# A change to a kernel

A Trainium2 kernel in raw Bass. Each change is traced through the code before it is run; then its result is given, and at the end why.

## The inputs

From the reference program:

~~~python
D_MODEL = 1024
BATCH = 1
SEQ = 2048
DEPTH = 1
F32 = jnp.float32
EPS = 1e-6
N_MEM = 256
D_MIX = D_MODEL
D_A = D_MIX // 4
D_B = D_MIX // 4
D_C = D_MIX // 4
D_D = D_MIX - D_A - D_B - D_C
HG_HEADS = 4
HG_DK = D_A // HG_HEADS
HG_DV = D_A // HG_HEADS
HG_CHUNK = 64
LRU_BLOCKS = 4
LRU_BW = D_B // LRU_BLOCKS
LRU_CONV = 4
LRU_C = 8.0
S5_GROUP = 16
S5_GROUPS = D_C // S5_GROUP
S5_STATE = 64
RW_HEADS = 4
RW_HD = D_D // RW_HEADS
RW_DECAY_LORA = 32
RW_A_LORA = 32
RW_G_LORA = 64
RW_LN_EPS = 64e-5
P_D = 3 * D_D + RW_DECAY_LORA + RW_A_LORA + RW_G_LORA
XA_HEADS = 4
XA_HD = D_MODEL // XA_HEADS
D_FF = 2816
FFN_CONV = 3
IN_SIZES = (D_A, D_A, D_A, D_A, D_B, D_B, D_C, P_D)
P_IN = sum(IN_SIZES)
IN_SPLITS = tuple(int(v) for v in np.cumsum(IN_SIZES)[:-1])
RW_SPLITS = tuple(int(v) for v in np.cumsum((D_D, D_D, D_D, RW_DECAY_LORA, RW_A_LORA, RW_G_LORA))[:-1])
kernel_name = 'hymba_style_hgrn2_rglru_s5_rwkv7_hybrid'
~~~

The reference program's inputs, by name, type and shape:

~~~text
x: float32 [1, 2048, 1024]
mem: float32 [1, 256, 1024]
lb_param: float32 [1, 256]
mix_norm: float32 [1, 1024]
w_in: float32 [1, 1024, 2688]
w_out: float32 [1, 1024, 1024]
hg_norm: float32 [1, 256]
lru_conv_w: float32 [1, 4, 256]
lru_conv_b: float32 [1, 256]
lru_wa: float32 [1, 4, 64, 64]
lru_ba: float32 [1, 4, 64]
lru_wx: float32 [1, 4, 64, 64]
lru_bx: float32 [1, 4, 64]
lru_lam: float32 [1, 4, 64]
lru_norm: float32 [1, 256]
s5_a_re: float32 [1, 16, 64]
s5_a_im: float32 [1, 16, 64]
s5_log_dt: float32 [1, 16]
s5_b_re: float32 [1, 16, 64, 16]
s5_b_im: float32 [1, 16, 64, 16]
s5_c_re: float32 [1, 16, 16, 64]
s5_c_im: float32 [1, 16, 16, 64]
s5_d: float32 [1, 256]
s5_w_glu: float32 [1, 256, 256]
s5_b_glu: float32 [1, 256]
s5_norm: float32 [1, 256]
rw_mu: float32 [1, 896]
rw_w0: float32 [1, 256]
rw_w_up: float32 [1, 32, 256]
rw_a0: float32 [1, 256]
rw_a_up: float32 [1, 32, 256]
rw_g_up: float32 [1, 64, 256]
rw_k_k: float32 [1, 256]
rw_k_a: float32 [1, 256]
rw_r_k: float32 [1, 4, 64]
rw_ln_g: float32 [1, 256]
rw_ln_b: float32 [1, 256]
xa_norm: float32 [1, 1024]
xa_mem_norm: float32 [1, 1024]
xa_wq: float32 [1, 1024, 1024]
xa_wkv: float32 [1, 1024, 2048]
xa_wo: float32 [1, 1024, 1024]
ffn_norm: float32 [1, 1024]
ffn_w_up: float32 [1, 1024, 5632]
ffn_conv_w: float32 [1, 3, 5632]
ffn_conv_b: float32 [1, 5632]
ffn_w_down: float32 [1, 2816, 1024]
final_norm: float32 [1024]
~~~

## The kernel

This version passes the check below. Parts that the changes do not touch are left out, as marked.

~~~python
from contextlib import ExitStack
import concourse.bass as bass
import numpy as np
from concourse import mybir
F32 = mybir.dt.float32
F32R = mybir.dt.float32r
I32 = mybir.dt.int32
ALU = mybir.AluOpType
ACT = mybir.ActivationFunctionType
AX_X = mybir.AxisListType.X
P = 128
SEQ, D_MODEL, N_MEM = 2048, 1024, 256
KT = D_MODEL // P
G2 = 2
TB = 512
NB = SEQ // TB
TC = 128
NCH = SEQ // TC
CB = TB // TC
EPS = 1e-6
RW_LN_EPS = 64e-5
LRU_C = 8.0
# ... lines 23 to 29 left out
FEATURES = (("lat", 20), ("k", 16), ("k", 17), ("r", 14), ("r", 15), ("v", 18), ("v", 19), ("bx", 10), ("bx", 11),
            ("by", 8), ("by", 9), ("f", 2), ("f", 3), ("q", 0), ("q", 1), ("g", 6), ("g", 7),
            ("a_v", 4), ("a_v", 5), ("c_u", 12), ("c_u", 13))
NF = len(FEATURES)
# ... lines 34 to 36 left out
class Signal:
    def __init__(self, sem, n=1, unit=1, seed=0):
        self.sem, self.n, self.unit, self.seed = sem, n, unit, seed
    def at(self, p, k=None, back=0):
        k = self.n if k is None else k + 1
        return self.sem, p * (self.n * self.unit) + ((self.seed - back) * self.n + k) * self.unit
    def seed_by(self, engine):
        engine.sem_inc(self.sem, self.seed * self.n * self.unit)
class Own:
    def __init__(self, engine, sem, p=0, n=0):
        self.engine, self.sem, self.p, self.n, self.k = engine, sem, p, n, 0
    def done(self, instruction, signal=None, k=0):
        if signal is None:
            instruction.then_inc(self.sem, 1)
            self.k += 1
            self.engine.wait_ge(self.sem, self.p * self.n + self.k)
        else:
            instruction.then_inc(signal.sem, 1)
            self.engine.wait_ge(*signal.at(self.p, k))
    def check(self):
        assert self.k == self.n, f"{self.k} instructions of its own in a pass, {self.n} were said"
def load_constants(nc, ctx, mixers, D):
    def sb(name, shape, dt=F32):
        return ctx.enter_context(nc.sbuf_tensor(name, shape, dt))
    def sem(name):
        return ctx.enter_context(nc.semaphore(name))
    n_prm = D["prm"].shape[1]
    prm = sb("prm_sb", [P, n_prm])
    cst = sb("cst", [P, 3 * P + TB])
    derived = sb("derived", [P, 8 * G2])
    masks = mixers.enter_context(nc.sbuf_tensor("masks_sb", [P, 2 * P + len(LEVELS) * HD], F32))
    lora = mixers.enter_context(nc.sbuf_tensor("lora_sb", [P, 6, P], F32))
    lru_w = mixers.enter_context(nc.sbuf_tensor("lru_w_sb", [P, 4, P], F32))
# ... lines 70 to 76 stand in the diff
        return prm[:, where[name] + t:where[name] + t + 1]
    def cols(name, n):
        return prm[:, where[name]:where[name] + n]
    def col_at(name, t):
        return prm[:, bass.ds(where[name] + t, 1)]
    C["col"], C["cols"], C["col_at"] = col, cols, col_at
# ... lines 83 to 116 stand in the diff
        def sb(name, shape, dt=F32):
            return mem.enter_context(nc.sbuf_tensor(name, shape, dt))
        def bank(name, shape):
            return mem.enter_context(nc.psum_tensor(name, shape, F32))
        def sig(name, n=1, unit=1, seed=0):
            return Signal(nc.alloc_semaphore(name), n, unit, seed)
# ... lines 123 to 129 stand in the diff
        z = sb("z", [P, Z_TILES, 1 + TB])
        z_last = sb("z_last", [P, 1])
        bx = sb("bx", [P, G2, LRU_TAPS - 1 + TB])
        T = {n: sb("t_" + n, [P, G2, TB]) for n in (
# ... lines 134 to 145 stand in the diff
        col, ident, headones, ones = C["col"], C["ident"], C["headones"], C["ones"]
# ... lines 147 to 157 stand in the diff
        z_mixed, lat_act, k_sq, ss_root, rk_ready = (sig("z_mixed", Z_TILES), sig("lat_act"), sig("k_sq", G2),
# ... lines 159 to 165 left out
        r_stored = sig("r_stored", G2, 16, 1)
# ... lines 167 to 188 stand in the diff
                    for a, name in enumerate(names):
                        for t in range(G2 if name != "r" else 0):
                            src = T["h" if name == "yb" else name][:, t]
# ... lines 192 to 194 left out
            def store(results):
                for out, src in results:
                    sp.dma_start(out, src).then_inc(stored.sem, 16)
            def store_last(p):
                at = bass.ds(p * CB, CB)
                def features(part, name, src):
                    for t in range(G2):
                        sp.dma_start(D[part][at, :, (SCAN if part == "scan" else LATE).index(name), t].rearrange("c p n -> p c n"),
                                     src[:, t].rearrange("p (c n) -> p c n", c=CB)).then_inc(stored.sem, 16)
                def tokens(name, src):
                    sp.dma_start(D[name][at].rearrange("c p n -> p c n"), src).then_inc(stored.sem, 16)
# ... lines 206 to 212 left out
                sp.wait_ge(*vaux_out.at(p, 3))
# ... lines 214 to 220 left out
                sp.wait_ge(*vaux_out.at(p, 5))
# ... lines 222 to 227 left out
                tokens("cu", tok[:, :, G2 * P:])
# ... lines 229 to 245 stand in the diff
                        sp.wait_ge(*z_mixed.at(p, 4))
                        sp.sem_inc(s1_hold, 1)
                        for t in range(G2):
                            out = D["scan"][bass.ds(p * CB, CB), :, SCAN.index("r"), t].rearrange("c p n -> p c n")
# ... lines 250 to 259 stand in the diff
        def late_tile(m):
            return T["a" if m < G2 else "f"][:, m % G2]
        @block.gpsimd
        def _(pool):
            def run(p, has_next):
# ... lines 265 to 284 stand in the diff
                    pe.matmul(aux_a[:, m % 2], lhs, rhs, start=True, stop=True).then_inc(aux_done.sem, 1)
                def dve_bank_free(m):
# ... lines 287 to 292 stand in the diff
                    if n in (9, 10):
# ... lines 294 to 301 left out
                    if n in (14, 15):
                        t = n - 14
# ... lines 304 to 322 stand in the diff
                        mm = pe.transpose(aux_a[:, m % 2, j * P:(j + 1) * P], late_tile(m)[:, j * P:(j + 1) * P], ident)
                    mm.then_inc(aux_done.sem, 1)
                for n in range(NF):
                    pe.wait_ge(*(proj_out.at(p, n - 3) if n >= 3 else proj_out.at(p, NF - 3 + n, back=1)))
                    pe.wait_ge(*w_split.at(p, n))
                    for k in range(KT):
                        if n == 0:
                            pe.wait_ge(*hn_ready.at(p, k))
                        at = slice(k * P, (k + 1) * P)
# ... lines 332 to 361 stand in the diff
            def norm_root(p):
                act.wait_ge(*ms_ready.at(p))
                act.activation(rstd[:], mean_sq[:], ACT.Sqrt).then_inc(root.sem, 1)
            ACT_OWN = 6
            def run(p, has_next):
                own = Own(act, act_own, p, ACT_OWN)
                act.wait_ge(*dve_end.at(p, back=1))
                act.wait_ge(*vaux_done.at(p, back=1))
# ... lines 370 to 375 stand in the diff
                    act.wait_ge(*aux_done.at(p, m))
                    own.done(act.activation(dst, aux_a[:, m % 2], func, bias=bias), aux_out, m)
                def root_b():
                    act.wait_ge(*vaux_out.at(p, 6))
# ... lines 380 to 397 left out
                for t in range(G2):
# ... lines 399 to 416 stand in the diff
                for t in range(G2):
                    act.activation(T["k"][:, t], T["k"][:, t], ACT.Copy, scale=C["one_minus_lb"][:, t:t + 1])
# ... lines 419 to 421 left out
                own.done(act.activation(T["ag"][:], T["ag"][:], ACT.Exp, scale=-1.0))
                for t in range(G2):
                    act.wait_ge(*csig_done.at(p, t))
                    act.activation(T["decay"][:, t], T["gr"][:, t], ACT.Exp, scale=C["log_a"][:, t:t + 1]).then_inc(a_ready.sem, 1)
                own.done(act.activation(T["e"][:], T["e"][:], ACT.Ln, bias=1.0), f_log)
                for t in range(G2):
                    last = act.activation(T["ag"][:, t], T["ag"][:, t], ACT.Ln, bias=1.0, scale=C["lb"][:, t:t + 1])
                own.done(last, lb_log)
                for t in range(G2):
                    own.done(act.activation(T["gr"][:, t], T["gr"][:, t], ACT.Tanh, scale=C["neg_log_a"][:, t:t + 1]),
                             th_ready, t)
                act.wait_ge(*lf_done.at(p))
                for t in range(G2):
                    take(15 + t, T["ag"][:, t], ACT.Silu)
                for t in range(G2):
# ... lines 437 to 439 left out
                for m in range(2 * G2):
                    if m + 1 < 2 * G2:
                        take(TOK + m + 1, late_tile(m + 1))
                    if m == (2 if has_next else 0):
                        act.wait_ge(*out_b.at(p))
# ... lines 445 to 453 stand in the diff
                        root_b()
# ... lines 455 to 470 stand in the diff
            start.done(dve.memset(h_last[:], 0.0))
# ... lines 472 to 491 stand in the diff
# ... lines 492 to 499 left out
                for t in range(G2):
                    dve.wait_ge(*proj_out.at(p, 7 + t))
                    xc = T["xc"][:, t]
                    last = LRU_TAPS - 1
# ... lines 504 to 510 left out
                for t in range(G2):
# ... lines 512 to 519 stand in the diff
                for t in range(G2):
# ... lines 521 to 526 left out
                    own.done(dve.tensor_scalar(T["a"][:, t], T["a"][:, t], col("rw_k_a", t), C["one_minus_ka"][:, t:t + 1],
                                               ALU.mult, ALU.add))
# ... lines 529 to 543 stand in the diff
                dve.wait_ge(*lb_log.at(p))
                for t in range(G2):
                    own.done(dve.tensor_tensor(T["e"][:, t], T["e"][:, t], T["ag"][:, t], ALU.add),
                             *((lf_done,) if t else ()))
                for t in range(G2):
                    own.done(dve.tensor_tensor_scan(T["cum"][:, t], chunk_start, T["e"][:, t], 0.0, ALU.mult, ALU.add))
                for t in range(G2):
                    dve.wait_ge(*th_ready.at(p, t))
                    own.done(dve.tensor_tensor(T["inv"][:, t], T["decay"][:, t], T["decay"][:, t], ALU.mult))
                    own.done(dve.scalar_tensor_tensor(T["gr"][:, t], T["inv"][:, t], 1.0, T["gr"][:, t], ALU.add, ALU.mult),
                             om_ready, t)
                    own.done(dve.tensor_tensor(T["xc"][:, t], T["xc"][:, t], T["gi"][:, t], ALU.mult))
                for t in range(G2):
                    dve.wait_ge(*vaux_done.at(p, 4 + t))
                    own.done(dve.tensor_copy(v_tok[:, :, t * P:(t + 1) * P], aux_v[:].rearrange("p (j n) -> p j n", j=CB)),
                             vaux_out, 4 + t)
                for t in range(G2):
                    dve.wait_ge(*om_root.at(p, t))
                    own.done(dve.tensor_tensor(T["xc"][:, t], T["xc"][:, t], T["gr"][:, t], ALU.mult))
                    own.done(dve.tensor_tensor_scan(T["h"][:, t], T["decay"][:, t], T["xc"][:, t], h_last[:, t:t + 1],
# ... lines 564 to 567 left out
                for t in range(G2):
                    dve.wait_ge(*proj_out.at(p, 15 + t))
# ... lines 570 to 576 stand in the diff
                own.done(dve.reciprocal(T["inv"][:, 0], T["inv"][:, 0]))
                for t in range(G2):
# ... lines 579 to 588 stand in the diff
    def sb(name, shape):
        return ctx.enter_context(nc.sbuf_tensor(name, shape, F32))
# ... lines 591 to 606 left out
def s5_first_powers(dve, me, S5, loaded, dt_done, decay_arg, angle, sines):
    v, raw, re, im, L = S5["v"], S5["raw"], S5["re"], S5["im"], S5_BLOCK
    ts, stt, tt = dve.tensor_scalar, dve.scalar_tensor_tensor, dve.tensor_tensor
    for x in (S5["b_pad"][:], S5["c_pad"][:, :, 0:L - 1], re[:, 0], im[:, 0]):
        last = dve.memset(x, 0.0)
    me.done(last)
    me.done(dve.memset(re[:, 0], 1.0))
    dve.wait_ge(*loaded.at(0, 1))
# ... lines 615 to 669 left out
def scan_chunks(nc, ctx, D, C, S5):
    with ExitStack() as mem:
        def sb(name, shape, dt=F32):
            return mem.enter_context(nc.sbuf_tensor(name, shape, dt))
        def bank(name, shape):
            return mem.enter_context(nc.psum_tensor(name, shape, F32))
        def sig(name, n=1, unit=1, seed=0):
            return Signal(nc.alloc_semaphore(name), n, unit, seed)
# ... lines 678 to 718 left out
        ident, level_mask, pair_mask = C["ident"], C["level_mask"], C["pair_mask"]
# ... lines 720 to 722 left out
        loaded = [sig(f"loaded{u}", 2, 16) for u in range(2)]
# ... lines 724 to 741 left out
        own = {n: sig("s2_own_" + n).sem for n in ("dve_a", "dve_b", "start", "s5", "s5_act")}
        s5_loaded, s5_tables, u_in = sig("s5_loaded", 2, 16), sig("s5_tables", 3, 16), sig("u_in", 1, 16)
        decay_arg, dt_done, angle, sines = sig("decay_arg"), sig("dt_done"), sig("angle"), sig("sines")
        block = mem.enter_context(nc.Block())
# ... lines 746 to 759 left out
        def _(sp):
            for s in stored:
                s.seed_by(sp)
            def load(p, u):
                at = bass.ds(p, 1)
                for dst, src in ((feats[u][:], D["scan"][at, :, 0:len(SCAN) - 1]), (cs[u][:, :, 1:], D["scan"][at, :, len(SCAN) - 1])):
                    names = " ".join("bcd"[:len(src.shape) - 2])
                    sp.dma_start(dst, src.rearrange(f"a p {names} -> (a p) {names}")).then_inc(loaded[u].sem, 16)
# ... lines 768 to 771 left out
            def run(i, k, u, steps, has_b):
                if steps > 0:
                    sp.wait_ge(*out_done.at(i + 1, back=2))
                    load_v(i + 1, 1 - u)
                if steps > 2:
                    sp.wait_ge(*raw_used.at(i + 1))
                    load(i + 3, 1 - u)
                if has_b:
                    sp.wait_ge(*oy_out.at(i))
                    sp.dma_start(D["oy"][bass.ds(i, 1)].rearrange("a p k t n -> (a p) k t n"), oy[u][:]).then_inc(stored[u].sem, 16)
# ... lines 782 to 817 left out
            def run(i, k, u, steps, has_b):
                if steps > 0:
                    n = i + 1
                    pool.wait_ge(*low_out.at(n))
                    pool.wait_ge(*inv_out.at(n - 1)) if has_b else None
                    for m in range(NI):
                        pool.tensor_tensor(off[:, m], low[:], heads(level_mask[:, m + 1:m + 2], HD), ALU.mult).then_inc(off_ready.sem, 1)
                if steps > 1:
                    if has_b:
                        pool.wait_ge(*scored_a.at(i, 1))
                    prepare(i + 2, k + 1, u)
# ... lines 829 to 1072 left out
            def blocks():
                return ((j, rows(j)) for j in range(2))
# ... lines 1075 to 1259 left out
        def sb(name, shape, dt=F32):
            return mem.enter_context(nc.sbuf_tensor(name, shape, dt))
        def sig(name, n=1, unit=1, seed=0):
            return Signal(nc.alloc_semaphore(name), n, unit, seed)
# ... lines 1264 to 1285 left out
        ident, ones, col = C["ident"], C["ones"], C["col"]
        loaded = sig("s5_late_loaded", 2, 16)
# ... lines 1288 to 1298 left out
        own_v = sig("s5_dve_own").sem
        block = mem.enter_context(nc.Block())
        @block.sync
        def _(sp):
            for dst, src in ((corner, "s5_corner"), (w_glu, "s5_glu")):
                sp.dma_start(dst[:], D[src]).then_inc(loaded.sem, 16)
            for b in range(NB):
                sp.wait_ge(*yc_ready.at(0, b))
                for t in range(G2):
                    sp.dma_start(D["late"][b * CB:(b + 1) * CB, :, len(LATE) - 1, t].rearrange("c p n -> p c n"),
                                 yt[:, t, b * TB:(b + 1) * TB].rearrange("p (c n) -> p c n", c=CB)).then_inc(stored.sem, 16)
            sp.wait_ge(*stored.at(0))
# ... lines 1311 to 1472 left out
        def sb(name, shape, dt=F32):
            return mem.enter_context(nc.sbuf_tensor(name, shape, dt))
        def sig(name, n=1, unit=1, seed=0):
            return Signal(nc.alloc_semaphore(name), n, unit, seed)
# ... lines 1477 to 1480 left out
        w = [sb(f"w_out_{n}", [P, KT, D_MODEL], F32R) for n in ("high", "low")]
        x_t = [sb(f"m_x{u}", [P, D_MODEL]) for u in range(2)]
# ... lines 1483 to 1485 left out
        mix = [[sb(f"mix_{n}{u}", [P, KT, TC], F32R) for n in ("high", "low")] for u in range(2)]
# ... lines 1487 to 1490 left out
        headones, col = C["headones"], C["col"]
        w_in = [sig(f"w_out_in{j}", 1, 16) for j in range(PIECES)]
        w_high, w_split = sig("w_out_high", PIECES), sig("w_out_split", PIECES)
        loaded = [sig(f"m_loaded{u}", 3, 16) for u in range(2)]
# ... lines 1495 to 1500 left out
        block = mem.enter_context(nc.Block())
# ... lines 1502 to 1519 left out
            def load_x(p, u):
                sp.dma_start(x_t[u][:], D["x"][bass.ds(p * TC, TC)]).then_inc(x_loaded[u].sem, 16)
# ... lines 1522 to 1579 left out
        def _(pool):
            def finish(p, u):
                pool.wait_ge(*S["rstd"].at(p))
                o = whole[u][:, 0:G2]
                Own(pool, own_pool, p, 1).done(pool.tensor_tensor(o, oy[u][:, 0], head_var[:, 0], ALU.mult))
                pool.tensor_tensor(o, o, late[u][:, AG], ALU.mult).then_inc(S["o_mixed"].sem, 1)
            def parts(p, i, u, has_before, has_next, has_after):
                if has_next:
                    finish(p + 1, 1 - u)
            tiles(nc.gpsimd.Fori, parts, lambda: finish(0, 0))
# ... lines 1590 to 1600 left out
            def high(p, u):
                act.wait_ge(*S["y_mixed"].at(p))
                act.wait_ge(*S["o_mixed"].at(p))
                act.wait_ge(*S["w_done"].at(p, back=2))
                act.activation(mix[u][0][:], whole[u][:], ACT.Copy).then_inc(S["mix_high"].sem, 1)
# ... lines 1606 to 1679 left out
        def sb(name, shape, dt=F32):
            return mem.enter_context(nc.sbuf_tensor(name, shape, dt))
        def sig(name, n=1, unit=1, seed=0):
            return Signal(nc.alloc_semaphore(name), n, unit, seed)
# ... lines 1684 to 1687 left out
        key_w = [sb(f"key_w_{n}", [P, KT, XA_HEADS * N_MEM], F32R) for n in ("high", "low")]
        val_w = [sb(f"val_w_{n}", [P, XA_HEADS * MT, D_MODEL], F32R) for n in ("high", "low")]
        ident, col, cols = C["ident"], C["col"], C["cols"]
# ... lines 1691 to 1818 left out
        x_t = [sb(f"s3_x{u}", [P, D_MODEL]) for u in range(NX)]
# ... lines 1820 to 1822 left out
        hn_t = [sb(f"hn_t_{n}", [P, KT, TC], F32R) for n in ("high", "low")]
# ... lines 1824 to 1827 left out
        prob_t = [sb(f"prob_t_{n}", [P, XA_HEADS * MT, TC], F32R) for n in ("high", "low")]
# ... lines 1829 to 1840 left out
        own = {n: sig("s3_own_" + n).sem for n in ("dve_soft", "dve_n1", "dve_n2", "dve_hn", "sp_hold")}
        block = mem.enter_context(nc.Block())
# ... lines 1843 to 1855 left out
            def load_x(i, c):
                sp.dma_start(buffer(c)[:], D["h1"][bass.ds((NX * i + c) * TC, TC)]).then_inc(x_loaded[c % NX].sem, 16)
# ... lines 1858 to 1932 left out
            def squares(c, ms, ss):
                act.activation(s3_junk[:], buffer(c)[:], ACT.Square, accum_out=ms[:]).then_inc(S[ss].sem, 1)
# ... lines 1935 to 2039 left out
def gated_mlp(nc, ctx, D, C):
    with ExitStack() as mem:
        def sb(name, shape, dt=F32):
            return mem.enter_context(nc.sbuf_tensor(name, shape, dt))
        def sem(name):
            return nc.alloc_semaphore(name)
# ... lines 2046 to 2065 left out
        sumsq, rms = sb("ffn_sumsq", [P, CB]), sb("ffn_rms", [P, CB])
# ... lines 2067 to 2079 left out
        def bank(name, s):
            return ps[:, (len(PRODUCTS) * s + PRODUCTS.index(name)) % NPS]
# ... lines 2082 to 2092 left out
        loaded = [sem(f"ffn_loaded{u}") for u in range(RING)]
        beside = sems("ffn_beside", ("b21", "b22"))
        down_high, down_split, down_used = sem("down_high"), sem("down_split"), sem("down_used")
        summed, added, squared, ms_ready, root_ready, inv_ready, scaled = (sem("ffn_" + n) for n in (
            "summed", "added", "squared", "ms_ready", "root_ready", "inv_ready", "scaled"))
# ... lines 2098 to 2138 left out
        gain, junk = region("p1")[:, 0:D_MODEL], region("p1")[:, D_MODEL:2 * D_MODEL]
        block = mem.enter_context(nc.Block())
        @block.sync
        def _(sp):
            def load_w(s):
                u = load_at["w", s][0]
                sp.dma_start(ring[:, u, 0:2 * D_MODEL].rearrange("p (g n) -> p g n", g=2), D["w_up"][s % FF_T])\
                  .then_inc(loaded[u], 16)
# ... lines 2147 to 2401 left out
        def _(dve):
# ... lines 2403 to 2496 left out
                dve.scalar_tensor_tensor(gate[:, s % 2], rows(s % 2, 0)[:, 1:1 + GT], C["col"]("ffn_conv_w1", s % FF_T),
                                         gate[:, s % 2], ALU.mult, ALU.add).then_inc(gate_one, 1)
            def gate_tap_two(s):
                dve.wait_ge(gate_one, s + 1)
                dve.scalar_tensor_tensor(gate[:, s % 2], rows(s % 2, 0)[:, 0:GT], C["col"]("ffn_conv_w0", s % FF_T),
                                         gate[:, s % 2], ALU.mult, ALU.add).then_inc(gate_two, 1)
# ... lines 2503 to 2505 left out
                dve.scalar_tensor_tensor(value(n), at[:, VAL + 1:SLOT - 1], C["col"]("ffn_conv_w1", f), value(n),
                                         ALU.mult, ALU.add).then_inc(value_one, 1)
                dve.wait_ge(value_one, n + 1)
                dve.scalar_tensor_tensor(value(n), at[:, VAL:SLOT - 2], C["col"]("ffn_conv_w0", f), value(n),
                                         ALU.mult, ALU.add).then_inc(value_two, 1)
# ... lines 2511 to 2536 left out
            for s in range(SETS):
                g, j = divmod(s, FF_T)
                more, turn = s + 1 < SETS, g + 1 < GROUPS and j == FF_T - 1
# ... lines 2540 to 2600 left out
            def mean(b, t, n):
                dve.wait_ge(squared, b * CB + t + n)
                dve.tensor_scalar(rms[:, t:t + n], sumsq[:, t:t + n], 1.0 / D_MODEL, EPS, ALU.mult, ALU.add).then_inc(ms_ready, n)
# ... lines 2604 to 2606 left out
            def scale(b, t):
# ... lines 2608 to 2628 left out
            dve.wait_ge(h2_in[(NB - 1) % 2], 16 * ((NB - 1) // 2 + 1))
# ... lines 2630 to 2657 left out
    at, n = {}, 0
    for name, a in parts.items():
        at[name] = n
        n += a.shape[1]
    return np.ascontiguousarray(np.concatenate(list(parts.values()), 1)), at
def constants():
# ... lines 2664 to 2666 left out
    cst = np.concatenate([np.eye(P), heads, np.ones((P, P)), reset], 1).astype(np.float32)
# ... lines 2668 to 2672 left out
def lay_out(i):
# ... lines 2674 to 2679 stand in the diff
    lora = np.zeros((P, 6, P), np.float32)
# ... lines 2681 to 2683 left out
    lru_w = np.zeros((P, 4, P), np.float32)
# ... lines 2685 to 2714 left out
def build(nc, D):
    with ExitStack() as ctx:
        with ExitStack() as mixers:
            C = load_constants(nc, ctx, mixers, D)
# ... lines 2719 to 2733 left out
    D = {n: nc.dram_tensor("in_" + n, a.shape, F32, kind="ExternalInput").ap() for n, a in arrays.items()}
    D["prm_at"] = prm_at
    for n, shape in SCRATCH.items():
        D[n] = nc.dram_tensor("scratch_" + n, shape, F32, kind="Internal").ap()
# ... lines 2738 to 2741 left out
~~~

## The check

Each version is built for the chip and then run in the instruction-level simulator with its race detector on. The run must end, and the outputs must be finite and agree with the reference within bounds. A version can fail by a data race, a semaphore race, a deadlock, NaN or inf, wrong values, a read of memory that it has not written, or a refusal by the build. The simulator fills memory that was never written with NaN and refuses most reads of bytes that still belong to an earlier tile.

## Change 1, to the kernel above

~~~diff
--- before.py
+++ after.py
@@ -70,7 +70,8 @@
     C = {"prm": prm, "ident": cst[:, 0:P], "headones": cst[:, P:2 * P], "ones": cst[:, 2 * P:3 * P], "reset": cst[:, 3 * P:],
          "pair_mask": masks[:, 0:2 * P].rearrange("p (m n) -> p m n", m=2),
          "level_mask": masks[:, 2 * P:].rearrange("p (m n) -> p m n", n=HD),
-         "lora": lora, "lru_w": lru_w, "loaded": sem("constants_loaded"), "loaded_n": 5 * 16,
+         "lora": lora, "lru_w": lru_w, "loaded": sem("constants_loaded"), "loaded_n": 3 * 16,
+         "first_loaded": sem("constants_first"), "first_loaded_n": 2 * 16,
          "prepared": sem("constants_prepared")}
     where = D["prm_at"]
     def col(name, t=0):
@@ -83,34 +84,33 @@
     d = [derived[:, G2 * i:G2 * (i + 1)] for i in range(8)]
     C["log_a"], C["neg_log_a"], C["one_minus_lb"], C["lb"], C["one_minus_ka"], C["zero"] = d[0], d[1], d[2], d[3], d[4], d[7]
     own_a, own_v = sem("prep_act_own"), sem("prep_dve_own")
-    with nc.Block() as block:
-        @block.sync
-        def _(sp):
-            for dst, src in ((prm[:], D["prm"]), (cst[:], D["cst"]), (masks[:], D["masks"]), (lora[:], D["lora"]),
-                             (lru_w[:], D["lru_w"])):
-                sp.dma_start(dst, src).then_inc(C["loaded"], 16)
-        @block.scalar
-        def _(act):
-            own = Own(act, own_a)
-            act.wait_ge(C["loaded"], C["loaded_n"])
-            own.done(act.activation(d[5], cols("lru_lam", G2), ACT.Abs))
-            own.done(act.activation(d[5], d[5], ACT.Exp, scale=-1.0))
-            own.done(act.activation(d[5], d[5], ACT.Ln, bias=1.0))
-        @block.vector
-        def _(dve):
-            own = Own(dve, own_v)
-            dve.wait_ge(C["loaded"], C["loaded_n"])
-            own.done(dve.memset(d[7], 0.0))
-            own.done(dve.tensor_scalar(d[6], cols("lru_lam", G2), -1.0, 0.0, ALU.mult, ALU.max))
-            dve.wait_ge(own_a, 3)
-            own.done(dve.tensor_tensor(d[6], d[6], d[5], ALU.add))
-            own.done(dve.tensor_scalar(d[0], d[6], -LRU_C, None, ALU.mult))
-            own.done(dve.tensor_scalar(d[1], d[6], LRU_C, None, ALU.mult))
-            own.done(dve.tensor_tensor(d[3], cols("lb_param", G2), cols("lb_param", G2), ALU.subtract))
-            own.done(dve.tensor_scalar(d[3], d[3], 0.0, None, ALU.max))
-            own.done(dve.tensor_scalar(d[2], d[3], -1.0, 1.0, ALU.mult, ALU.add))
-            own.done(dve.tensor_scalar(d[4], cols("rw_k_a", G2), -1.0, 1.0, ALU.mult, ALU.add))
-            dve.memset(d[7], 0.0).then_inc(C["prepared"], 1)
+    def load_first(sp):
+        for dst, src in ((cst[:], D["cst"]), (prm[:], D["prm"])):
+            sp.dma_start(dst, src).then_inc(C["first_loaded"], 16)
+    def load_rest(sp):
+        for dst, src in ((lora[:], D["lora"]), (lru_w[:], D["lru_w"]), (masks[:], D["masks"])):
+            sp.dma_start(dst, src).then_inc(C["loaded"], 16)
+    def prepare_on_act(act):
+        own = Own(act, own_a)
+        act.wait_ge(C["first_loaded"], C["first_loaded_n"])
+        own.done(act.activation(d[5], cols("lru_lam", G2), ACT.Abs))
+        own.done(act.activation(d[5], d[5], ACT.Exp, scale=-1.0))
+        own.done(act.activation(d[5], d[5], ACT.Ln, bias=1.0))
+    def prepare_on_dve(dve):
+        own = Own(dve, own_v)
+        dve.wait_ge(C["first_loaded"], C["first_loaded_n"])
+        own.done(dve.memset(d[7], 0.0))
+        own.done(dve.tensor_scalar(d[6], cols("lru_lam", G2), -1.0, 0.0, ALU.mult, ALU.max))
+        own.done(dve.tensor_tensor(d[3], cols("lb_param", G2), cols("lb_param", G2), ALU.subtract))
+        own.done(dve.tensor_scalar(d[3], d[3], 0.0, None, ALU.max))
+        own.done(dve.tensor_scalar(d[2], d[3], -1.0, 1.0, ALU.mult, ALU.add))
+        own.done(dve.tensor_scalar(d[4], cols("rw_k_a", G2), -1.0, 1.0, ALU.mult, ALU.add))
+        dve.wait_ge(own_a, 3)
+        own.done(dve.tensor_tensor(d[6], d[6], d[5], ALU.add))
+        own.done(dve.tensor_scalar(d[0], d[6], -LRU_C, None, ALU.mult))
+        own.done(dve.tensor_scalar(d[1], d[6], LRU_C, None, ALU.mult))
+        dve.memset(d[7], 0.0).then_inc(C["prepared"], 1)
+    C["load_first"], C["load_rest"], C["prepare_on_act"], C["prepare_on_dve"] = load_first, load_rest, prepare_on_act, prepare_on_dve
     return C
 def project_and_prepare(nc, ctx, D, C):
     with ExitStack() as mem:
@@ -123,7 +123,9 @@
         WR = 3
         w_ring = sb("w_ring", [P, WR, D_MODEL])
         w_high, w_low = (sb("w_" + n, [P, WR, D_MODEL], F32R) for n in ("high", "low"))
-        x_t = sb("x_t", [P, CB, D_MODEL])
+        x_tok = sb("x_tok", [P, D_MODEL])
+        x_turned = sb("x_turned", [P, KT, TB])
+        diag = sb("rstd_diag", [P, 2, P])
         hn = [sb(f"hn_{n}", [P, KT, TB], F32R) for n in ("high", "low")]
         mean_sq = sb("mean_sq", [P, CB])
         rstd = sb("rstd", [P, CB])
@@ -134,12 +136,12 @@
             "by", "f", "q", "ag", "e", "k", "csig", "a", "kk", "b", "kp", "dg", "bonus", "sq", "inv",
             "xc", "gr", "gi", "decay")}
         T["cum"], T["h"] = T["e"], T["gi"]
-        junk = T["f"][:].rearrange("p t n -> p (t n)")
+        first_tok = [T[n][:].rearrange("p t n -> p (t n)") for n in ("xc", "gr", "gi", "decay")]
         dz = T["inv"][:, 0]
         tok = sb("tok", [P, CB, 2 * G2 * P])
         v_tok = sb("v_tok", [P, CB, G2 * P])
         h_last = sb("h_last", [P, G2])
-        turn = bank("turn", [P, 2, TB])
+        rstd_wide = bank("rstd_wide", [P, TB])
         proj = bank("proj", [P, 3, TB])
         aux_a = bank("aux_a", [P, 2, TB])
         aux_v = bank("aux_v", [P, TB])
@@ -147,11 +149,13 @@
         chunk_start = C["reset"]
         TOK = NF - 2 * G2
         NA = 10 + 2 * G2
-        x_in = sig("x_in", 1, 16)
+        x_in, first_x_in = sig("x_in", CB, 16), [sig(f"first_x_in{j}", 1, 16) for j in range(CB)]
+        xt_in = [sig(f"xt_in{k}", 1, 16) for k in range(KT)]
         w_high_ready, w_split = sig("w_high_ready", NF), sig("w_split", NF)
         w_in = [sig(f"w_in{s}", len(range(s, NF, WR)), 16) for s in range(WR)]
-        sumsq, ms_ready, root, xn_ready = sig("sumsq"), sig("ms_ready"), sig("root"), sig("xn_ready")
-        turned, hn_ready = sig("turned", KT), sig("hn_ready", KT)
+        sumsq, ms_ready, root = sig("sumsq", CB), sig("ms_ready"), sig("root")
+        diag_ready, wide_ready, x_normed = sig("diag_ready", CB), sig("wide_ready", CB), sig("x_normed", KT)
+        hn_free, hn_high, hn_ready = sig("hn_free", KT), sig("hn_high", KT), sig("hn_ready", KT)
         proj_done, proj_out = sig("proj_done", NF, 1, 1), sig("proj_out", NF, 1, 1)
         aux_done, aux_out = sig("aux_done", NA), sig("aux_out", NA, 1, 1)
         vaux_done, vaux_out = sig("vaux_done", 7, 1, 1), sig("vaux_out", 7, 1, 1)
@@ -167,22 +171,32 @@
         dve_end = sig("dve_end", 1, 1, 1)
         stored = sig("stored", (len(SCAN) + 3) * G2 + 3, 16, 1)
         dve_own, act_own = sig("s1_dve_own").sem, sig("s1_act_own").sem
-        norm_dve, norm_act, gain_dve = (sig(n).sem for n in ("norm_dve_own", "norm_act_own", "gain_dve_own"))
+        norm_dve = sig("norm_dve_own").sem
         s1_hold = sig("s1_hold").sem
         block = mem.enter_context(nc.Block())
-        def blocks(fori, run):
-            with fori(0, NB - 1) as p:
-                run(p, True)
-            run(NB - 1, False)
+        def blocks(run):
+            for p in range(NB):
+                run(p, p < NB - 1)
+        def x_tile(p, j):
+            return x_tok[:] if p else first_tok[j]
         @block.sync
         def _(sp):
-            def load_x(p):
-                sp.dma_start(x_t[:], D["x"][bass.ds(p * TB, TB)].rearrange("(j p) n -> p j n", p=P)).then_inc(x_in.sem, 16)
+            def load_x(p, j):
+                done = x_in if p else first_x_in[j]
+                sp.dma_start(x_tile(p, j), D["x"][p * TB + j * P:p * TB + (j + 1) * P]).then_inc(done.sem, 16)
+            def load_x_turned(p):
+                for k in range(KT):
+                    sp.dma_start(x_turned[:, k], D["x_t"][k, :, p * TB:(p + 1) * TB]).then_inc(xt_in[k].sem, 16)
             def load_w(n):
                 sp.dma_start(w_ring[:, n % WR], D["w_feat"][n].rearrange("p k n -> p (k n)")).then_inc(w_in[n % WR].sem, 16)
-            load_x(0)
-            for n in range(WR):
-                load_w(n)
+            for j in range(CB):
+                load_x(0, j)
+            C["load_first"](sp)
+            load_w(0)
+            load_x_turned(0)
+            load_w(1)
+            C["load_rest"](sp)
+            load_w(2)
             def results(p):
                 at = bass.ds(p * CB, CB)
                 for part, names in (("scan", SCAN), ("late", LATE[:4])):
@@ -229,17 +243,19 @@
                 sp.wait_ge(*dve_end.at(p))
                 features("late", "yb", T["h"])
             def run(p, has_next, has_before=True):
+                if has_next:
+                    load_x(p + 1, 0)
+                    sp.wait_ge(*hn_ready.at(p))
+                    load_x_turned(p + 1)
                 if has_before:
                     sp.wait_ge(*dve_end.at(p - 1))
-                    sp.sem_inc(s1_hold, 1)
                     left = list(results(p - 1))
-                if has_next:
-                    sp.wait_ge(*turned.at(p))
-                    sp.sem_inc(s1_hold, 1)
-                    load_x(p + 1)
                 for n in range(WR, NF + (WR if has_next else 0)):
                     sp.wait_ge(*proj_done.at(p, n - WR))
                     load_w(n % NF)
+                    if has_next and n in (8, 10, 12):
+                        sp.wait_ge(*sumsq.at(p + 1, n // 2 - 4))
+                        load_x(p + 1, n // 2 - 3)
                     if has_before and n < WR + 5:
                         store(left[(n - WR) * 5:(n - WR + 1) * 5])
                     if n == 9:
@@ -250,10 +266,8 @@
                             sp.dma_start(out, z[:, 3 + t, 1:].rearrange("p (c n) -> p c n", c=CB)).then_inc(r_stored.sem, 16)
             r_stored.seed_by(sp)
             stored.seed_by(sp)
-            run(0, True, False)
-            with nc.sync.Fori(1, NB - 1) as p:
-                run(p, True)
-            run(NB - 1, False)
+            for p in range(NB):
+                run(p, p < NB - 1, p > 0)
             store_last(NB - 1)
             sp.wait_ge(*stored.at(NB - 1))
             sp.wait_ge(*r_stored.at(NB - 1))
@@ -265,20 +279,19 @@
                 for n in range(NF):
                     pool.wait_ge(*w_high_ready.at(p, n))
                     pool.tensor_tensor(w_low[:, n % WR], w_ring[:, n % WR], w_high[:, n % WR], ALU.subtract).then_inc(w_split.sem, 1)
-            blocks(nc.gpsimd.Fori, run)
+            blocks(run)
         @block.tensor
         def _(pe):
             for s in (proj_done, vaux_done):
                 s.seed_by(pe)
-            pe.wait_ge(C["loaded"], C["loaded_n"])
-            def turn_block(p):
-                pe.wait_ge(*xn_ready.at(p))
-                for k in range(KT):
-                    if k >= 2:
-                        pe.wait_ge(*hn_ready.at(p, k - 2))
-                    for j in range(CB):
-                        mm = pe.transpose(turn[:, k % 2, j * P:(j + 1) * P], x_t[:, j, k * P:(k + 1) * P], ident)
-                    mm.then_inc(turned.sem, 1)
+            pe.wait_ge(C["first_loaded"], C["first_loaded_n"])
+            def spread_rstd(p):
+                if p:
+                    pe.wait_ge(*x_normed.at(p - 1))
+                for j in range(CB):
+                    pe.wait_ge(*diag_ready.at(p, j))
+                    pe.matmul(rstd_wide[:, j * P:(j + 1) * P], ones, diag[:, j % 2], start=True, stop=True)\
+                      .then_inc(wide_ready.sem, 1)
             def run(p, has_next):
                 def for_act(m, lhs, rhs):
                     pe.wait_ge(*(aux_out.at(p, m - 2) if m >= 2 else aux_out.at(p, m + NA - 2, back=1)))
@@ -287,6 +300,7 @@
                     pe.wait_ge(*(vaux_out.at(p, m - 1) if m else vaux_out.at(p, back=1)))
                 def small_products(n):
                     if n == 6:
+                        pe.wait_ge(C["loaded"], C["loaded_n"])
                         pe.wait_ge(*lat_act.at(p))
                         for m in range(6):
                             for_act(m, C["lora"][:, m], z[:, 0, 1:])
@@ -304,19 +318,21 @@
                         pe.wait_ge(*rk_ready.at(p, t))
                         dve_bank_free(2 + t)
                         pe.matmul(aux_v[:], headones, T["sq"][:, t], start=True, stop=True).then_inc(vaux_done.sem, 1)
+                    if n == 15 and has_next:
+                        spread_rstd(p + 1)
                     if n in (16, 17):
                         t = n - 16
                         dve_bank_free(4 + t)
                         for j in range(CB):
                             mm = pe.transpose(aux_v[:, j * P:(j + 1) * P], z[:, 5 + t, 1 + j * P:1 + (j + 1) * P], ident)
                         mm.then_inc(vaux_done.sem, 1)
-                def sum_of_squares_b():
+                def sum_of_squares_b(p):
                     pe.wait_ge(*out_b_sq.at(p))
-                    dve_bank_free(6)
+                    pe.wait_ge(*vaux_out.at(p, 5))
                     for t in range(G2):
                         mm = pe.matmul(aux_v[:], ones, T["sq"][:, t], start=t == 0, stop=t == G2 - 1)
                     mm.then_inc(vaux_done.sem, 1)
-                def with_tokens_across(m):
+                def with_tokens_across(m, p):
                     pe.wait_ge(*proj_out.at(p, TOK + m))
                     pe.wait_ge(*aux_out.at(p, 10 + m - 2))
                     for j in range(CB):
@@ -332,30 +348,38 @@
                         for i, (lhs, rhs) in enumerate(((w_high[:, n % WR, at], hn[0]), (w_high[:, n % WR, at], hn[1]),
                                                         (w_low[:, n % WR, at], hn[0]))):
                             mm = pe.matmul(proj[:, n % 3], lhs, rhs[:, k], start=k == i == 0, stop=k == KT - 1 and i == 2)
+                        if n == NF - 1 and has_next and k < KT - 1:
+                            mm.then_inc(hn_free.sem, 1)
                     mm.then_inc(proj_done.sem, 1)
                     small_products(n)
+                    if n == 0 and p:
+                        with_tokens_across(2 * G2 - 1, p - 1)
+                        sum_of_squares_b(p - 1)
                     if n == NF - 2 and not has_next:
-                        sum_of_squares_b()
+                        sum_of_squares_b(p)
                     if n > TOK:
-                        with_tokens_across(n - 1 - TOK)
-                with_tokens_across(2 * G2 - 1)
-                if has_next:
-                    turn_block(p + 1)
-                    sum_of_squares_b()
-            turn_block(0)
-            blocks(nc.tensor.Fori, run)
+                        with_tokens_across(n - 1 - TOK, p)
+                if not has_next:
+                    with_tokens_across(2 * G2 - 1, p)
+            spread_rstd(0)
+            blocks(run)
         @block.scalar
         def _(act):
             for s in (proj_out, aux_out):
                 s.seed_by(act)
-            act.wait_ge(C["prepared"], 1)
-            def squares(p):
-                own = Own(act, norm_act, p, CB - 1)
-                act.wait_ge(*x_in.at(p))
-                for j in range(CB):
-                    own.done(act.activation(junk, x_t[:, j], ACT.Square, accum_out=mean_sq[:, j:j + 1]),
-                             *((sumsq,) if j == CB - 1 else ()))
-                own.check()
+            def squares(p, j):
+                act.wait_ge(*(x_in.at(p - 1, j) if p else first_x_in[j].at(0)))
+                act.activation(x_tile(p, j), x_tile(p, j), ACT.Square, accum_out=mean_sq[:, j:j + 1]).then_inc(sumsq.sem, 1)
+            def high_tokens(p):
+                for k in range(KT):
+                    act.wait_ge(*x_normed.at(p, k))
+                    if p:
+                        act.wait_ge(*free_at(p, k))
+                    act.activation(hn[0][:, k], x_turned[:, k], ACT.Copy).then_inc(hn_high.sem, 1)
+            def free_at(p, k):
+                if k == KT - 1:
+                    return proj_done.at(p - 1, NF - 1)
+                return hn_free.sem, (p - 1) * (KT - 1) + k + 1
             def high(p, n):
                 act.wait_ge(*w_in[n % WR].at(p, n // WR))
                 act.activation(w_high[:, n % WR], w_ring[:, n % WR], ACT.Copy).then_inc(w_high_ready.sem, 1)
@@ -370,6 +394,10 @@
                 def take(n, dst, func=ACT.Copy):
                     if n + 2 < NF:
                         high(p, n + 2)
+                    elif has_next:
+                        high(p + 1, n + 2 - NF)
+                    if n == NF - 1 and has_next:
+                        high_tokens(p + 1)
                     act.wait_ge(*proj_done.at(p, n))
                     own.done(act.activation(dst, proj[:, n % 3], func), proj_out, n)
                 def take_small(m, dst, func, bias=0.0):
@@ -399,18 +427,22 @@
                     act.wait_ge(*z_mixed.at(p, 1 + t))
                     own.done(act.activation(T["sq"][:, t], z[:, 1 + t, 1:], ACT.Square, scale=col("rw_k_k", t)), k_sq, t)
                 if has_next:
-                    squares(p + 1)
+                    squares(p + 1, 0)
                 for t in range(G2):
                     take(9 + t, T["by"][:, t], ACT.Gelu_apprx_tanh)
+                    if has_next:
+                        squares(p + 1, 1 + t)
                 act.wait_ge(*vaux_out.at(p, 1))
                 own.done(act.activation(T["inv"][:], T["inv"][:], ACT.Sqrt), ss_root)
-                if has_next:
-                    norm_root(p + 1)
                 for m in range(2 * G2):
                     take_small(6 + m, T["gr" if m < G2 else "gi"][:, m % G2], ACT.Sigmoid,
                                col("lru_ba" if m < G2 else "lru_bx", m % G2))
                 for t in range(G2):
                     take(11 + t, T["f"][:, t])
+                    if has_next and not t:
+                        squares(p + 1, 3)
+                if has_next:
+                    norm_root(p + 1)
                 for t in range(G2):
                     take(13 + t, T["q"][:, t], ACT.Silu)
                 own.done(act.activation(T["k"][:], T["f"][:], ACT.Sigmoid, scale=-1.0))
@@ -445,9 +477,6 @@
                         for t in range(G2):
                             own.done(act.activation(T["sq"][:, t], T["h"][:, t], ACT.Square), *((out_b_sq,) if t else ()))
                     act.wait_ge(*aux_done.at(p, 10 + m))
-                    if m == 2 * G2 - 1 and has_next:
-                        for n in range(2):
-                            high(p + 1, n)
                     own.done(act.activation(tok[:, :, m * P:(m + 1) * P], aux_a[:, m % 2].rearrange("p (j n) -> p j n", j=CB),
                                             ACT.Copy), aux_out, 10 + m)
                     if m == 2 * G2 - 2 and not has_next:
@@ -455,16 +484,19 @@
                 if has_next:
                     root_b()
                 own.check()
-            squares(0)
+            for j in range(CB):
+                squares(0, j)
             norm_root(0)
-            for n in range(2):
-                high(0, n)
-            blocks(nc.scalar.Fori, run)
+            high(0, 0)
+            high_tokens(0)
+            high(0, 1)
+            C["prepare_on_act"](act)
+            act.wait_ge(C["prepared"], 1)
+            blocks(run)
         @block.vector
         def _(dve):
             for s in (vaux_out, conv_done, dve_end):
                 s.seed_by(dve)
-            dve.wait_ge(C["prepared"], 1)
             start = Own(dve, sig("s1_dve_start").sem)
             start.done(dve.memset(z[:, :, 0:1], 0.0))
             start.done(dve.memset(bx[:, :, 0:LRU_TAPS - 1], 0.0))
@@ -472,20 +504,24 @@
             def mean_square(p):
                 dve.wait_ge(*sumsq.at(p))
                 dve.tensor_scalar(mean_sq[:], mean_sq[:], 1.0 / D_MODEL, EPS, ALU.mult, ALU.add).then_inc(ms_ready.sem, 1)
-            def scale_block(p):
+            def diagonals(p):
                 own = Own(dve, norm_dve, p, 1)
                 dve.wait_ge(*root.at(p))
                 own.done(dve.reciprocal(rstd[:], rstd[:]))
                 for j in range(CB):
-                    last = dve.tensor_scalar(x_t[:, j], x_t[:, j], rstd[:, j:j + 1], None, ALU.mult)
-                last.then_inc(xn_ready.sem, 1)
-            def gained(p):
-                own = Own(dve, gain_dve, p, KT)
+                    if j >= 2:
+                        dve.wait_ge(*wide_ready.at(p, j - 2))
+                    dve.tensor_scalar(diag[:, j % 2], ident, rstd[:, j:j + 1], None, ALU.mult).then_inc(diag_ready.sem, 1)
+            def normed(p):
+                dve.wait_ge(*wide_ready.at(p))
                 for k in range(KT):
-                    dve.wait_ge(*turned.at(p, k))
-                    own.done(dve.tensor_scalar(hn[0][:, k], turn[:, k % 2], col("mix_norm", k), None, ALU.mult))
-                    dve.scalar_tensor_tensor(hn[1][:, k], turn[:, k % 2], col("mix_norm", k), hn[0][:, k], ALU.mult,
-                                             ALU.subtract).then_inc(hn_ready.sem, 1)
+                    dve.wait_ge(*xt_in[k].at(p))
+                    dve.scalar_tensor_tensor(x_turned[:, k], x_turned[:, k], col("mix_norm", k), rstd_wide[:], ALU.mult, ALU.mult)\
+                       .then_inc(x_normed.sem, 1)
+            def low_tokens(p):
+                for k in range(KT):
+                    dve.wait_ge(*hn_high.at(p, k))
+                    dve.tensor_tensor(hn[1][:, k], x_turned[:, k], hn[0][:, k], ALU.subtract).then_inc(hn_ready.sem, 1)
             def run(p, has_next):
                 own = Own(dve, dve_own, p, 59)
                 for n in range(Z_TILES):
@@ -512,8 +548,6 @@
                     dve.wait_ge(*aux_out.at(p, t))
                     own.done(dve.tensor_tensor_scan(T["csig"][:, t], chunk_start, T["decay"][:, t], 0.0, ALU.mult, ALU.add),
                              csig_done, t)
-                if has_next:
-                    mean_square(p + 1)
                 for t in range(G2):
                     dve.wait_ge(*vaux_done.at(p, t))
                     own.done(dve.tensor_scalar(T["inv"][:, t], aux_v[:], 1e-24, None, ALU.max), vaux_out, t)
@@ -529,15 +563,18 @@
                     own.done(dve.tensor_tensor(T["kp"][:, t], k, T["a"][:, t], ALU.mult))
                     own.done(dve.scalar_tensor_tensor(T["sq"][:, t], z[:, 3 + t, 1:], col("rw_r_k", t), T["kp"][:, t],
                                                       ALU.mult, ALU.mult), rk_ready, t)
-                if has_next:
-                    scale_block(p + 1)
                 for t in range(G2):
                     dve.wait_ge(*proj_out.at(p, 11 + t))
                     own.done(dve.tensor_scalar(T["ag"][:, t], T["f"][:, t], -40.0, None, ALU.max),
                              *((f_clamped,) if t else ()))
+                if has_next:
+                    mean_square(p + 1)
+                    diagonals(p + 1)
                 for t in range(G2):
                     dve.wait_ge(*vaux_done.at(p, 2 + t))
                     own.done(dve.tensor_tensor(T["bonus"][:, t], z[:, 5 + t, 1:], aux_v[:], ALU.mult), vaux_out, 2 + t)
+                if has_next:
+                    normed(p + 1)
                 dve.wait_ge(*f_log.at(p))
                 for t in range(G2):
                     own.done(dve.scalar_tensor_tensor(T["e"][:, t], T["f"][:, t], 0.0, T["e"][:, t], ALU.min, ALU.subtract))
@@ -570,7 +607,7 @@
                     own.done(dve.tensor_scalar(T["ag"][:, t], T["ag"][:, t], col("hg_norm", t), None, ALU.mult),
                              *((ag_ready,) if t else ()))
                 if has_next:
-                    gained(p + 1)
+                    low_tokens(p + 1)
                 dve.wait_ge(*vaux_done.at(p, 6))
                 own.done(dve.tensor_scalar(T["inv"][:, 0], aux_v[:], 1.0 / (G2 * P), EPS, ALU.mult, ALU.add), vaux_out, 6)
                 dve.wait_ge(*b_root.at(p))
@@ -579,10 +616,13 @@
                     own.done(dve.scalar_tensor_tensor(T["h"][:, t], T["h"][:, t], col("lru_norm", t), T["inv"][:, 0],
                                                       ALU.mult, ALU.mult), *((dve_end,) if t else ()))
                 own.check()
+            dve.wait_ge(C["first_loaded"], C["first_loaded_n"])
             mean_square(0)
-            scale_block(0)
-            gained(0)
-            blocks(nc.vector.Fori, run)
+            diagonals(0)
+            normed(0)
+            low_tokens(0)
+            C["prepare_on_dve"](dve)
+            blocks(run)
 S5_GROUPS, S5_STATE, S5_WIDTH = 16, 64, 16
 S5_BLOCK = P // S5_WIDTH
 def s5_buffers(nc, ctx):
@@ -2674,6 +2714,7 @@
     a, k = {}, lambda w: w.reshape(KT, P, -1).transpose(1, 0, 2)
     w_in = i["w_in"][0]
     a["x"] = i["x"][0]
+    a["x_t"] = i["x"][0].T.reshape(KT, P, SEQ)
     a["w_feat"] = np.stack([k(w_in[:, c * P:(c + 1) * P]) for _, c in FEATURES])
     a["prm"], at = parameter_columns(i)
     a["cst"], a["masks"] = constants()
~~~

### Trace

1. The diff, in order.
- Constants: `first_loaded` (cst and prm, 32) is split from `loaded` (lora, lru_w and masks, 48). Preparation becomes functions called inside stage 1.
- Buffers: `x_t` is replaced by `x_tok`, `x_turned` and `diag`. `first_tok` aliases `xc`, `gr`, `gi` and `decay`. Bank `turn` becomes `rstd_wide`.
- Signals: `x_in` has n = 4, and `first_x_in`, `xt_in`, `sumsq` with n = 4, `diag_ready`, `wide_ready`, `x_normed`, `hn_free` and `hn_high` appear or change.
- Loops are unrolled, and the sync queue gets a new load order with waits on `sumsq` at n = 8, 10 and 12.
- PE: `spread_rstd` at n = 15, `hn_free` increments, and tail products moved into the next pass.
- ACT: `squares` per tile, `high_tokens`, and `high(p + 1, ...)` inside `take`. DVE: `diagonals`, `normed` and `low_tokens`.
- Host: `a["x_t"]` is the transposed x.

2. Constants. DVE waits for `first_loaded` at 32 before `ident` and `prm` are used, and 32 is the sum of exactly two DMAs. PE waits for the same value before `ones`, and for `loaded` at 48 at n = 6, before `C["lora"]`. ACT waits for `prepared` before the passes. In `prepare_on_dve`, the add into `d[6]` follows `wait_ge(own_a, 3)`, and ACT runs its three steps without waiting for DVE preparation. No cycle arises there.

3. Space. PSUM takes 1 + 3 + 2 + 1 = 7 banks of 8. SBUF in this stage changes by 4 + 16 + 1 - 16 = 5 KiB per partition; the total cannot be formed from the printed lines.

4. First block. The four tiles land in `xc`, `gr`, `gi` and `decay`, each 2 × 512 = 1024 floats, the width of one x row. `squares(0, j)` waits on its own semaphore and increments `sumsq` to 4. `mean_square(0)` waits for 4, then come the root and the reciprocal. Are `diag` slots reused too soon? j = 2 waits for `wide_ready` 1 and j = 3 for 2, so both matmul reads are over. The product `ones.T @ diag` puts rstd of token n in column n on all partitions, as `normed` needs. Its operands are one PSUM tensor, one SBUF tensor and a pointer scalar, within the Trainium skill's limit of one PSUM tensor input.

5. `x_turned` reuse. `load_x_turned(p + 1)` follows `hn_ready.at(p)`, 8 per pass. Each of those increments comes after ACT's `hn_high` for that k and from the DVE subtract itself, so both readers of the old bytes are finished.

6. `x_tok` reuse across passes. Could `load_x(2, 0)` overwrite the tile while `squares(1, 3)` reads it? ACT's `norm_root(1)` waits for `ms_ready`, which DVE raises only after `sumsq` 8, and `take(13)` follows `norm_root`. The sync queue has by then waited for `proj_done.at(0, 20)`, which needs `proj_out` 17. The order holds if the queue gets that far, so the added waits need a run by hand.

7. Sync queue, pass 0, `has_next` true. Before the loop `load_w(0)`, `load_w(1)` and `load_w(2)` are issued. The loop starts at n = 3. Each trip does `sp.wait_ge(*proj_done.at(p, n - WR))` and `load_w(n % NF)`, so n = 3 to 8 issue weights 3 to 8. At n = 8 comes `sp.wait_ge(*sumsq.at(p + 1, n // 2 - 4))`, that is `sumsq.at(1, 0)`: 1 × 4 + 1 = 5. The first block supplied 4. The fifth increment is `squares(1, 0)`. Until it arrives the queue issues neither weight 9 nor weight 10.

8. What does ACT do before `squares(1, 0)`? In `run`, `squares(p + 1, 0)` stands after the `k_sq` loop and directly before `take(9 + t, T["by"][:, t], ...)`. Some earlier takes are in lines left out. Their position can still be fixed: `take(9)` ends with a wait on `proj_out.at(0, 9)`, a cumulative count (21 of seed plus 10), and takes 0 to 8 supply its first nine increments of the pass. No printed code lies between `squares(p + 1, 0)` and `take(9)`, so `take(7)` and `take(8)` come before `squares(1, 0)`.

9. `take(7)` begins with `if n + 2 < NF: high(p, n + 2)`, giving `high(0, 9)`. This waits on `w_in[9 % 3].at(0, 9 // 3)`. `w_in[0]` has unit 16 and seed 0, so the value is 4 × 16 = 64. Its first four increments in pass 0 come from weights 0, 3, 6 and 9. With the sync queue stopped at n = 8, only 0, 3 and 6 were issued, so the semaphore stays at 48.

10. Can anything else break this? `load_w` is called only on the sync queue, in its program order; no other engine increments `w_in`. `sumsq` is incremented only by `squares`, on ACT. ACT cannot pass its wait in `high(0, 9)`, since the Trainium skill's PSUM page says ScalarE's queue is strict FIFO. The circle is: sync needs `sumsq` 5, which needs ACT past `take(7)`, which needs `w_in[0]` 64, which needs sync past n = 8. DMA speed does not enter.

11. Is the stop reached at all? Weight 8 needs `proj_done.at(0, 5)`, and its wait on `sumsq` follows in the same trip. Projections 0 to 5 need only weights 0 to 5. `high(0, 8)`, called in `take(6)`, needs weight 8, which is issued before the stop. So both parties arrive at their waits in pass 0.

12. Remaining places. `free_at(1, k)` gives k + 1 for k below 7, matching seven `hn_free` increments per pass on the last feature, with `proj_done` for k = 7. `spread_rstd(1)` waits for `x_normed.at(0)`, already met. Moving the fourth token tile and the b sum after n = 0 of the next pass lies beyond the stop. No earlier race shows in the printed preamble.

13. Weighing: the circle in steps 7 to 10 is fixed by counts and program order in pass 0, on every schedule, and any later risk is not reached. The forecast is a hang, with sync waiting for `sumsq` 5 and ACT waiting for `w_in0` at 64.

Verdict before the run: it deadlocks (chance of passing: 4 in 100).

### Result

The version deadlocked.

~~~text
DeadlockException: Deadlock detected!
simulate(): machine quiescent with 58 timeline(s) still parked — deadlock:
  core 0 I-3240: parked on SemWait { wait: SyncWait { sync_type: semaphore, id: 120, ant_name: Some("w_in0"), wait_mode: sem_ge_imm, wait_value: Some(64), wait_reg: None }, receive_overhead_ns: 8 }
  core 0 I-4233: parked on SemWait { wait: SyncWait { sync_type: semaphore, id: 133, ant_name: Some("proj_out"), wait_mode: sem_ge_imm, wait_value: Some(29), wait_reg: None }, receive_overhead_ns: 7 }
  core 0 I-438: parked on SemWait { wait: SyncWait { sync_type: semaphore, id: 118, ant_name: Some("w_high_ready"), wait_mode: sem_ge_imm, wait_value: Some(10), wait_reg: None }, receive_overhead_ns: 35 }
[cut]
~~~

## Trying a fix

Steps 7 to 9: `w_in0` 64 is `high(0, 9)`, `w_high_ready` 10 its unmet result. The `sumsq` waits move past weights 10, 12 and 14. Another circle: at n = 15 PE needs `vaux_out.at(p, 2)`, behind `diagonals`, which needs `wide_ready` from the later `spread_rstd`; hence n = 14.

~~~diff
--- before.py
+++ after.py
@@ -254,7 +254,7 @@
                     sp.wait_ge(*proj_done.at(p, n - WR))
                     load_w(n % NF)
-                    if has_next and n in (8, 10, 12):
-                        sp.wait_ge(*sumsq.at(p + 1, n // 2 - 4))
-                        load_x(p + 1, n // 2 - 3)
+                    if has_next and n in (10, 12, 14):
+                        sp.wait_ge(*sumsq.at(p + 1, n // 2 - 5))
+                        load_x(p + 1, n // 2 - 4)
                     if has_before and n < WR + 5:
                         store(left[(n - WR) * 5:(n - WR + 1) * 5])
@@ -319,5 +319,5 @@
                         dve_bank_free(2 + t)
                         pe.matmul(aux_v[:], headones, T["sq"][:, t], start=True, stop=True).then_inc(vaux_done.sem, 1)
-                    if n == 15 and has_next:
+                    if n == 14 and has_next:
                         spread_rstd(p + 1)
                     if n in (16, 17):
~~~

`squares(1, 0)` to `squares(1, 2)` need weights up to 10, 11 and 12, now issued before their waits; `squares(1, 3)` needs weight 13, and its tile loads after weight 14. At n = 14 PE needs only `vaux_out` 1 and `rk_ready` before spreading, and `diagonals` needs projections up to 12. Semaphore counts and space stay. The risk is left-out waits and races in the moved tail products, which the first hang hid; a pass is likely. Chance of passing: 81 in 100.

The patched version passed the check.

The pass confirms that the two moves together leave no hang and no race in the check; the patched version was not run on a chip. It tried neither hunk alone, so the n = 14 move rests on counts. The forecast's "only" is too strong: `pe.wait_ge(*w_split.at(p, n))` also precedes. The patch cures the fault. Later tiles are asked for two features later, and the second `headones` product now stands behind `spread_rstd`.

## Why change 1 failed

Two rules bear on this case; the first decides the run. A wait in the queue that issues weights may stand only behind every weight that its signaller needs before it can signal, lookahead included. A two-slot buffer's producer must not wait for a consumer that is queued behind a product needing the producer's later work.

Before the change, sync waited for `turned.at(p)` ahead of its weight loop, which needed no later weight. `scale_block` waited for no product of PE, and `turn_block` came at the end of the pass. The change put `sumsq` waits among the weights. It also made `diagonals` wait at j = 2 for `wide_ready`, while PE could reach `spread_rstd` only after the product whose bank DVE frees with the first `bonus`, after `diagonals`. The first stop hid this circle.

A chip would hang too: the waits can never be met, and the debugging page names unsatisfiable semaphore waits as a cause of hangs (not run).

The trace in hindsight. The forecast was right, and steps 7 to 10 decided it. Step 8 partly rested on left-out takes, deduced from the cumulative `proj_out` count. Step 3 left the SBUF total open; the build accepted it. Step 12 passed over two more circles. At n = 10 sync waits for `sumsq` 6, from `squares(1, 1)` after `take(9)`, whose `high(0, 11)` needs weight 11, not yet issued; in the patched version that wait is at n = 12. For `spread_rstd(1)` the step weighed `x_normed.at(0)` but not the place at n = 15 against the `wide_ready` waits in `diagonals`; the patched version has it at n = 14.

To carry over. When a wait for another engine's progress is put into a queue that also issues prefetches or products, count which later ones stand behind it and whether that engine needs one of them, lookahead such as `high(p, n + 2)` and buffer-free waits included, before it can post the awaited increment. After finding one circle, count the sibling waits too.
